# A change to a kernel

A Trainium2 kernel in Tile. Each change is traced through the code before it is run; then its result is given, and at the end why.

## The inputs

From the reference program:

~~~python
D_MODEL = 1024
BATCH = 1
SEQ = 1024
DEPTH = 1
MEM_LEN = 256
CHUNK = 128
SG_GROUPS = 8
SG_GROUP_DIM = 64
SG_WIDTH = SG_GROUPS * SG_GROUP_DIM
MLA_HEADS = 8
MLA_NOPE = 64
MLA_ROPE = 32
MLA_V = 64
MLA_QK = MLA_NOPE + MLA_ROPE
MLA_Q_RANK = 384
MLA_KV_RANK = 256
MLA_WIDTH = MLA_HEADS * MLA_V
MEM_HEADS = 4
MEM_HEAD_DIM = 128
MEM_WIDTH = MEM_HEADS * MEM_HEAD_DIM
N_BRANCH = 3
D_FF = 2816
ROPE_BASE = 10000.0
EPS = 1e-6
Q_BLOCK = 128
NEG = -1e30
COL_U = 0
COL_V = COL_U + SG_WIDTH
COL_CQ = COL_V + SG_WIDTH
COL_CKV = COL_CQ + MLA_Q_RANK
COL_KR = COL_CKV + MLA_KV_RANK
COL_QM = COL_KR + MLA_ROPE
COL_GATE = COL_QM + MEM_WIDTH
IN_COLS = COL_GATE + N_BRANCH * D_MODEL
kernel_name = "hybrid_gated_sgu_mla_memxattn_macaron"
_drawn_inputs = setup_inputs
def setup_inputs(seed: int = 0) -> dict:
    key = jax.random.key(seed)
    ks = iter(jax.random.split(key, 40))
    def nrm(shape, scale):
        return jax.random.normal(next(ks), shape, jnp.float32) * scale
    def gain(n):
        return 1.0 + nrm((DEPTH, n), 0.05)
    L = DEPTH
    d = D_MODEL
    x = nrm((BATCH, SEQ, d), 1.0)
    mem = nrm((BATCH, MEM_LEN, d), 1.0)
    offset = jax.random.randint(next(ks), (BATCH, 1), 0, 1024, dtype=jnp.int32)
    positions = offset + jnp.arange(SEQ, dtype=jnp.int32)[None, :]
    return {
        "x": x,
        "mem": mem,
        "positions": positions,
        "ffn1_norm": gain(d),
        "ffn1_w_gu": nrm((L, d, 2 * D_FF), d ** -0.5),
        "ffn1_w_down": nrm((L, D_FF, d), D_FF ** -0.5),
        "mix_norm": gain(d),
        "w_in": nrm((L, d, IN_COLS), d ** -0.5),
        "b_gate": nrm((L, N_BRANCH * d), 0.02),
        "sg_ln_g": gain(SG_WIDTH),
        "sg_ln_b": nrm((L, SG_WIDTH), 0.02),
        "sg_w": nrm((L, SG_GROUPS, CHUNK, CHUNK), 0.5 * CHUNK ** -0.5),
        "sg_b": 1.0 + nrm((L, SG_GROUPS, CHUNK), 0.1),
        "mla_cq_norm": gain(MLA_Q_RANK),
        "mla_w_uq": nrm((L, MLA_Q_RANK, MLA_HEADS * MLA_QK), MLA_Q_RANK ** -0.5),
        "mla_ckv_norm": gain(MLA_KV_RANK),
        "mla_w_ukv": nrm((L, MLA_KV_RANK, MLA_HEADS * (MLA_NOPE + MLA_V)), MLA_KV_RANK ** -0.5),
        "mla_q_norm": gain(MLA_QK),
        "mla_k_norm": gain(MLA_QK),
        "mem_norm": gain(d),
        "mem_w_kv": nrm((L, d, 2 * MEM_WIDTH), d ** -0.5),
        "mem_q_norm": gain(MEM_HEAD_DIM),
        "mem_k_norm": gain(MEM_HEAD_DIM),
        "w_branch_a": nrm((L, SG_WIDTH, d), SG_WIDTH ** -0.5),
        "w_branch_b": nrm((L, MLA_WIDTH, d), MLA_WIDTH ** -0.5),
        "w_branch_c": nrm((L, MEM_WIDTH, d), MEM_WIDTH ** -0.5),
        "w_out": nrm((L, d, d), d ** -0.5),
        "ffn2_norm": gain(d),
        "ffn2_w_gu": nrm((L, d, 2 * D_FF), d ** -0.5),
        "ffn2_w_down": nrm((L, D_FF, d), D_FF ** -0.5),
    }
def setup_inputs(seed=0):
    import zlib
    import numpy as np
    out = dict(_drawn_inputs(seed))
    spreads = {}
    factors = {'ffn1_norm': 2.752,
     'b_gate': 8.0,
     'sg_ln_g': 53.845,
     'sg_ln_b': 200.0,
     'mla_cq_norm': 8.0,
     'mla_ckv_norm': 8.0,
     'mla_q_norm': 8.0,
     'mla_k_norm': 8.0,
     'mem_norm': 8.0,
     'mem_q_norm': 8.0,
     'mem_k_norm': 8.0,
     'ffn2_norm': 3.354,
     'sg_b': 8.0}
    for name, (base, spread) in spreads.items():
        noise = np.random.default_rng([zlib.crc32(name.encode()), seed]).standard_normal(out[name].shape)
        drawn = base * np.exp(spread * noise) if base else spread * noise
        out[name] = __import__('jax').numpy.asarray(drawn.astype(out[name].dtype))
    for name, factor in factors.items():
        out[name] = (out[name] * factor).astype(out[name].dtype)
    return out
~~~

## The kernel

This version passes the check below. Parts that the changes do not touch are left out, as marked.

~~~python
from contextlib import ExitStack
from itertools import chain
import concourse.bass as bass
import concourse.tile as tile
from concourse import mybir
from concourse._compat import with_exitstack
from concourse.masks import make_identity
F32 = mybir.dt.float32
F32R = mybir.dt.float32r
BF16 = mybir.dt.bfloat16
I32 = mybir.dt.int32
ACT = mybir.ActivationFunctionType
ALU = mybir.AluOpType
AXX = mybir.AxisListType.X
P = 128
D = 1024
S = 1024
DT = D // P
NT = S // P
# ... lines 20 to 23 left out
H = 8
NOPE = 64
ROPE = 32
QK = NOPE + ROPE
VD = 64
QR = 384
KVR = 256
MH = 4
# ... lines 32 to 37 left out
QM = U + SGW // P
CQ = QM + MH
CKV = CQ + QR // P
KR = CKV + KVR // P
UNITS = (KR + 1) // 2
MEM_AT = 8
TIE = 0
class Kernel:
    def __init__(self, ctx, tc, a, out):
        self.tc, self.nc, self.a, self.out, self.last = tc, tc.nc, a, out, None
# ... lines 48 to 50 left out
        self.hp = pool("hp", 16)
# ... lines 52 to 54 left out
        self.ps = pool("ps", 1, space=bass.MemoryType.PSUM)
        self.dram = pool("dram", 1, space=bass.MemoryType.DRAM)
    def h4(self, dt=F32):
        return self.hp.tile([P, 2, 512], dt, name="h4", tag="h", bufs=16)
# ... lines 59 to 61 left out
    def x4(self, dt=F32):
        return self.xp.tile([P, 2, 512], dt, name="x4", tag="x", bufs=10)
    def split_pair(self, room=None):
        return tuple((room or self.x4)(F32R).rearrange("p a w -> p (a w)") for _ in range(2))
    def raw(self, dt=F32):
        return self.wp.tile([P, D], dt, name="raw", tag="raw", bufs=3)
    def wide(self, tag, dt=F32R):
        return self.wp.tile([P, D], dt, name=tag, tag=tag, bufs=5)
    def row(self):
        return self.tp.tile([P, 512], F32, name="t", tag="t", bufs=6)
    def fetch(self, src, rooms=()):
        n, width = src.shape[1:]
        per, rooms = D // width, list(rooms)
        for k0 in range(0, n, per):
            m = min(per, n - k0)
            raw = rooms.pop(0)().rearrange("p a w -> p (a w)") if rooms else self.raw()
            raw = raw[:, :m * width]
            self.nc.sync.dma_start(raw, src[:, k0:k0 + m, :].rearrange("p k w -> p (k w)"))
            yield m, width, raw
    def load(self, src, tiles=None, **kw):
        return self.convert(self.fetch(src), tiles, **kw)
    def convert(self, fetched, tiles=None, pool=(), copy=None):
        out, at = [], 0
        for m, width, raw in fetched:
            hi, lo = tiles() if tiles else (self.wide("whi"), self.wide("wlo"))
# ... lines 87 to 94 left out
    def single(self):
        return self.pm.tile([P, 512], F32, name="one", tag="one", bufs=4)
    def banks(self, name):
        return self.tc.tile_pool(name=name, bufs=1, space=bass.MemoryType.PSUM)
    def bank(self):
        return self.ps.tile([P, 512], F32, name="bank", tag="b", bufs=4)
    def split(self, hi, lo, src, eng=None, copy=None):
        (copy or self.nc.scalar.copy)(hi, src)
        return (eng or self.nc.vector).tensor_tensor(lo, src, hi.bitcast(F32), op=ALU.subtract)
    def split_gain(self, hi, lo, src, g, late=False):
        i = self.nc.scalar.activation(hi, src, ACT.Copy, scale=g)
        if late:
            self.after(i, self.last)
        self.nc.vector.scalar_tensor_tensor(
            lo, in0=src, scalar=g, in1=hi.bitcast(F32), op0=ALU.mult, op1=ALU.subtract
        )
# ... lines 111 to 114 left out
        self.last = mmul(out, s[1], m[0], start=False, stop=last, **kw)
# ... lines 116 to 124 left out
        for _ in range(3):
# ... lines 126 to 145 left out
    def rms(self, ss, n, width):
        return self.drain(self.rms_steps(ss, n, width))
# ... lines 148 to 157 left out
        self.ones = const.tile([P, 1], F32, name="ones")
# ... lines 159 to 200 left out
        half = ROPE // 2
# ... lines 202 to 209 left out
        room = [self.row().rearrange("p (k t f) -> p k t f", k=4, t=NT) for _ in range(2)]
# ... lines 211 to 270 left out
        half = ROPE // 2
        c1, s2, c2, s1 = tabs
# ... lines 273 to 278 left out
        eng.tensor_tensor(r[0], x1, c1, op=ALU.mult)
        eng.tensor_tensor(r[1], x2, s2, op=ALU.mult)
        eng.tensor_tensor(r[2], x2, c2, op=ALU.mult)
        eng.tensor_tensor(r[3], x1, s1, op=ALU.mult)
        eng.tensor_tensor(o1, r[0], r[1], op=ALU.subtract)
        eng.tensor_tensor(o2, r[2], r[3], op=ALU.add)
    def norm_feed(self, acc, x, w, eng=None, late=False):
# ... lines 286 to 291 left out
        (eng or self.nc.vector).tensor_tensor(acc, acc, sq, op=ALU.add)
        return acc
    def token_sums(self, acc, late=False, bank=None):
# ... lines 295 to 302 left out
    def norm_scale(self, r, late=False, bank=None):
        n = r.shape[-1]
        b = (bank or self.bank)()
        for t in range(n):
            i = self.nc.tensor.transpose(
                b[:, t * P:(t + 1) * P], r[:, t:t + 1].to_broadcast([P, P]), self.ident)
            if late and t == 0:
                self.after(i, self.last)
        return b[:, :n * P]
# ... lines 312 to 320 left out
    def norm_put(self, hi, lo, x, g, scale, eng=None):
        self.split(hi, lo, self.norm_rows(x, g, scale), eng)
    def to_feature(self, dst, srcs, gain=None):
# ... lines 324 to 334 left out
        raw = self.raw()
# ... lines 336 to 353 left out
        acc = [None] * 2
# ... lines 355 to 358 left out
        acc = [None] * 2
# ... lines 360 to 363 left out
    def qkv(self, cq, ckv, krs, krr, eps, rc, aside):
        nc, a, tc = self.nc, self.a, self.tc
        half = ROPE // 2
        wq = self.load(a["mla_w_uq"])
        wk = [self.load(a["mla_w_ukv"][g]) for g in range(2)]
        T = 2
# ... lines 370 to 454 left out
    def branches(self, br, yt, sink, halves, rooms=(), first=3):
        nc, a, w, rooms = self.nc, self.a, {}, list(rooms)
# ... lines 457 to 485 left out
        st = self.small.tile([P, 2, 6], F32, name="bn", tag="bn")
# ... lines 487 to 516 left out
        yt, st = [], {}
# ... lines 518 to 565 left out
        nc.vector.tensor_tensor(x, x, r.unsqueeze(2).to_broadcast([P, nh, MD]), op=ALU.mult)
# ... lines 567 to 569 left out
            x = [p.tile([P, D], F32, name=f"{n}_{y}") for y in ("hi", "lo")]
# ... lines 571 to 616 left out
            def turn(i):
                pt = [tuple(self.wide(n).rearrange("p (h q) -> p h q", h=MH) for n in ("whi", "wlo")) for _ in range(2)]
                for k, pr in enumerate(st[i]):
                    for m in range(2):
                        self.to_feature4(
                            tuple(t[:, :, k * P:(k + 1) * P] for t in pt[m]),
                            [pr[:, hh, m * P:(m + 1) * P] for hh in range(MH)])
                st[i] = pt
# ... lines 625 to 661 left out
    def attention(self, vv, before):
        nc, tc = self.nc, self.tc
        scale = QK ** -0.5
        yt, st, qkt, ysum, inv = [], {}, {}, {}, {}
        with tc.tile_pool(name="att", bufs=1) as p:
# ... lines 667 to 719 left out
            def turn(h, j):
                prs, out = st[h, j], []
                for c in range(j + 1):
                    if c % 2 == 0:
                        hi, lo = (self.wide(n).rearrange("p (c q) -> p c q", c=2) for n in ("whi", "wlo"))
                    b = self.bank()
                    order = (2 * c + 1, 2 * c)
                    for s, kk in enumerate(order):
                        for t in range(2):
                            if kk <= 2 * j + t:
                                at = (2 * s + t) * P
                                nc.tensor.transpose(b[:, at:at + P], prs[t][:, kk * P:(kk + 1) * P], self.ident)
                    dst = hi[:, c % 2], lo[:, c % 2]
# ... lines 733 to 739 left out
            def value(h, j):
# ... lines 741 to 747 left out
                rows, other = slice(own, own + VD), slice(VD - own, 2 * VD - own)
# ... lines 749 to 792 left out
        self.pair = {}
# ... lines 794 to 835 left out
    def branch_b(self, yb, mc, w4):
# ... lines 837 to 839 left out
        rooms = iter([self.x4, self.x4, self.raw, self.raw, self.raw, self.h4, self.h4, self.x4])
        rooms2 = iter([w4, w4, w4, self.x4])
        t2, diff = {}, {}
        def put(room, src, j, *names):
            hi, lo = room(F32R), room(F32R)
            self.split(hi, lo, src)
            for i, n in enumerate(names):
                op[n][j] = hi[:, i], lo[:, i]
        def step(j):
            raw = self.wide("wlo", F32)
# ... lines 850 to 852 left out
            hi, lo = self.wide("whi"), self.wide("wlo")
# ... lines 854 to 872 left out
            def first():
                if j % 2 == 0:
                    t2[j // 2] = [next(rooms2)(F32R) for _ in range(2)]
                diff[j], v = self.row(), nc.vector
                v.tensor_tensor(s[1][:, 0], s[1][:, 0], s[0][:, 0], op=ALU.subtract)
                v.tensor_tensor(diff[j], s[1][:, 1], s[1][:, 0], op=ALU.subtract)
                op["t2"][j] = tuple(x[:, j % 2] for x in t2[j // 2])
                self.split(*op["t2"][j], diff[j])
            def second():
                t = diff.pop(j).unsqueeze(1).to_broadcast([P, 2, 512])
                nc.vector.tensor_tensor(s[0], s[0], t, op=ALU.subtract)
                put(self.h4, s[0], j, "t3", "t4")
# ... lines 885 to 892 left out
    def project(self, operands, norm, sink, ffn, load):
# ... lines 894 to 899 left out
        def weights(n, q):
            split = n not in ("s1", "s4")
            raw = [(stage.pop(0) if stage else self.raw)()] if split else [self.wide(x, F32) for x in ("whi", "wlo")]
# ... lines 903 to 911 left out
            if split:
                hi, lo = self.wide("whi"), self.wide("wlo")
                self.split(hi, lo, raw[0])
            else:
                hi, lo = (x.bitcast(F32R) for x in raw)
            two = [x.rearrange("p (c w) -> p c w", c=2) for x in (hi, lo)]
            ws[n, 2 * q], ws[n, 2 * q + 1] = ([x[:, i] for x in two] for i in range(2))
        def product(out, n, u, t, first=False, mid=None):
            while todo and (u % 2 == 0 and todo[0] in ahead[n, u // 2] or (n, u) not in ws):
                weights(*todo.pop(0))
            w = ws.pop((n, u))
            for j in range(4):
                self.mm3(
                    out, tuple(x[:, j * P:(j + 1) * P] for x in w), op[t][j],
                    first and j == 0, j == 3, skip_group_check=True)
                if j == 1 and mid:
                    mid()
        v = nc.vector
        t = norm.t.t
        def add(half, c, b, last=False):
            x = norm.x(half, c)
            v.tensor_tensor(x, x, b, op=ALU.add)
            if last:
                norm.feed(half, c)
                sink(half, c)
        def scale(c):
# ... lines 938 to 943 left out
        def cast(name, p, x):
            hi, lo = (self.h4(F32R) for _ in range(2))
# ... lines 946 to 988 left out
        def close():
# ... lines 990 to 1018 left out
            lo = cast("b22", 0, t[0, 2])
# ... lines 1020 to 1023 left out
            lo = cast("b22", 1, t[0, 3])
# ... lines 1025 to 1028 left out
            lo = cast("t3", 0, t[0, 0])
            times(1)
            lo2 = cast("t3", 1, t[0, 1])
# ... lines 1032 to 1034 left out
            lo()
# ... lines 1036 to 1047 left out
        return close
    def store(self, rows, half, c):
        cols = slice(half * 512, half * 512 + 512)
        n = 1 if half == 1 and c >= DT - 2 else 2
        if n == 1 or c % 2:
            self.nc.sync.dma_start(
                self.out[c - n + 1:c + 1, :, cols].rearrange("c p t -> p c t"),
                rows.t[half, c // 2][:, c % 2 - n + 1:c % 2 + 1])
    def store_end(self, rows, c, e):
        cols = slice(512 + e.start, 512 + e.stop)
        self.nc.sync.dma_start(self.out[c, :, cols], rows(1, c)[:, e])
    def run(self):
        nc, tc, a = self.nc, self.tc, self.a
        x1d, x2d = (self.dram.tile([2, DT // 2, P, 2, 512], F32, name=n) for n in ("x1d", "x2d"))
        def from_input(rows, half, p):
            cols = slice(half * 512, half * 512 + 512)
            nc.sync.dma_start(
                rows.take(half, p), a["x"][2 * p:2 * p + 2, :, cols].rearrange("c p t -> p c t"))
        def keep(dst, rows, half, c):
            if c % 2:
                nc.sync.dma_start(dst[half, c // 2], rows.t[half, c // 2])
        with tc.tile_pool(name="f1", bufs=1) as fp, self.banks("f1ps") as self.pm:
            self.constants()
# ... lines 1071 to 1077 stand in the diff
            next(late)
            rows = Rows(self)
            norm = OpNorm(self, rows, lambda: self.g_mix)
            gates = Gates(self, a["w_in"], fp, norm)
            r0 = self.const.tile([P, 4], F32, name="r0")
            first = norm.first()
            first[1] = lambda: (nc.vector.tensor_copy(r0, norm.r[0]), norm.turn(0))
            def sink(half, c):
                norm.feed(half, c)
                keep(x1d, rows, half, c)
            ffn.down(
                rows, lambda half, p: from_input(rows, half, p), sink,
                gates.schedule(first), late)
            gates.run(x1d, r0)
            self.z = self.sig = gates.z
            self.zparts = gates.parts
        with self.banks("mixps") as self.pm:
            y = self.mixer(norm)
        with tc.tile_pool(name="f2", bufs=1) as fp, self.banks("f2ps") as self.pm:
            rows = Rows(self)
            norm = OpNorm(self, rows, lambda: self.g_ffn2)
            ffn = SwiGLU(self, a["ffn2_w_gu"], a["ffn2_w_down"], fp, norm, 2)
            op = self.branch_b(*y, ffn.w4)
            close = self.project(
                op, norm, lambda half, c: keep(x2d, norm.t, half, c), ffn,
                lambda half, p: nc.sync.dma_start(rows.take(half, p), x1d[half, p]))
            E = mybir.EngineType
            with tc.manual_schedule(engines={E.PE, E.DVE, E.Activation}):
                w = close()
                t1 = [ffn.w4] * 3 + [self.x4]
                ffn.units(
                    (0, 1), w, extra=2, kinds=(self.single, self.single, self.bank, self.bank, self.bank),
                    late=1, turn=3, rooms=lambda dt: t1.pop(0)(dt),
                    opening=[(0, "b22"), (1, "b22"), (0, "t3"), (1, "t3"), (2, "b22"), (2, "t3")])
            ffn.spill(0, self.x4)
            ffn.up(3)
            rows = Rows(self)
            ffn.down(
                rows, lambda half, p: nc.sync.dma_start(rows.take(half, p), x2d[half, p]),
                lambda half, c: self.store(rows, half, c), final=[slice(0, 256), slice(256, 512)])
# ... lines 1118 to 1125 left out
class OpNorm:
    def __init__(self, k, rows, gain, scaled=False):
        self.k, self.x, self.t, self.gain, self.scaled = k, rows, rows, gain, scaled
        self.acc, self.r, self.s, self.op = {}, {}, {}, {}
    def feed(self, half, c, eng=None):
        self.acc[half] = self.k.norm_feed(self.acc.get(half), self.x(half, c), 512, eng)
    def sums(self, half):
        k = self.k
        self.r[half] = k.rms(k.token_sums(self.acc.pop(half), late=k.last is not None), 4, D)
    def turn(self, half):
        k = self.k
        self.s[half] = k.norm_scale(self.r[half], late=k.last is not None)
    def norm(self, half, p):
        t, s, v = self.t.t[half, p], self.s[half], self.k.nc.vector
        if self.scaled:
            v.tensor_tensor(t, t, s.unsqueeze(1).to_broadcast([P, 2, 512]), op=ALU.mult)
            return t
        for k in range(2):
            c = 2 * p + k
            v.scalar_tensor_tensor(
                t[:, k], in0=t[:, k], scalar=self.gain()[:, c:c + 1], in1=s, op0=ALU.mult, op1=ALU.mult)
        return t
    def put(self, name, p, src, room=None):
        k = self.k
        hi, lo = ((room or k.h4)(F32R) for _ in range(2))
        k.split(hi, lo, src)
        self.op.setdefault(name, {})[p] = (hi, lo)
    def first(self):
        return [lambda: self.sums(0), lambda: self.turn(0), lambda: self.part(0), lambda: self.part(1)]
    def part(self, p):
        for piece in self.pieces(p):
            piece()
    def pieces(self, p):
        t, v = self.t.t, self.k.nc.vector
        def rows():
            self.norm(0, 2 + p)
            self.norm(0, p)
        def low():
            v.tensor_tensor(t[0, p], t[0, 2 + p], t[0, p], op=ALU.subtract)
            self.put("t3", p, t[0, p])
        return rows, lambda: self.put("b22", p, t[0, 2 + p]), low
    def t2(self, p):
        t = self.t.t[1, p]
        self.k.nc.vector.tensor_tensor(t, self.t.t[0, p], t, op=ALU.add)
        return t
    def t1(self, p):
        t = self.t.t[0, 2 + p]
        self.k.nc.vector.tensor_tensor(t, t, self.t.t[1, p], op=ALU.subtract)
        return t
    def t4(self, p):
        t = self.t.t[1, 2 + p]
        self.k.nc.vector.tensor_tensor(t, t, self.t.t[1, p], op=ALU.subtract)
        return t
# ... lines 1179 to 1185 stand in the diff
        return self.k.raw(dt).rearrange("p (a w) -> p a w", a=2)
    def fetch(self, f, rooms=None):
        t = [room() for room in rooms or [self.k.x4] * 4]
        for p in range(2):
            self.nc.sync.dma_start(t[p], self.w[f][:, 2 * p:2 * p + 2])
        self.quad[f] = t
    def sums(self, f):
        (a1, a2, sa, sb), v = self.quad[f], self.nc.vector
        a11, a12, a22, a21 = a1[:, 0], a1[:, 1], a2[:, 0], a2[:, 1]
        s2, s1, s3, s4 = sa[:, 0], sa[:, 1], sb[:, 0], sb[:, 1]
        if f in self.summed:
            return
        self.summed.add(f)
        i = v.tensor_tensor(s3, a11, a21, op=ALU.subtract)
        if self.mark is not None:
            self.k.after(i, self.mark)
        v.tensor_tensor(s2, a22, s3, op=ALU.subtract)
        v.tensor_tensor(s4, a12, s2, op=ALU.subtract)
# ... lines 1204 to 1214 stand in the diff
    def product(self, out, w, name, op, first=True, mid=None):
        for j in range(4):
            m = tuple(x[:, j % 2] for x in self.norm.op[op][j // 2])
            s = tuple(x[:, j * P:(j + 1) * P] for x in w[name])
            self.k.mm3(out, s, m, first and j == 0, j == 3, skip_group_check=True)
            if j == 1 and mid:
# ... lines 1221 to 1226 stand in the diff
        pass
    def unit(self, f, after=False, begun=None, w=None):
        k, nc = self.k, self.nc
        if begun is None:
            self.sums(f)
            w = w or {}
            for p in "astl":
                if not (p == "a" and "a11" in w or p == "s" and "s2" in w):
                    w |= self.weights(f, p)
            del self.quad[f]
            a, x, y = (k.single(), k.single(), k.bank()) if after else (k.bank(), k.single(), k.single())
        else:
            x0, y, w, kind = begun
            a, x = kind(), kind()
            w |= self.weights(f, "l")
# ... lines 1242 to 1248 stand in the diff
        self.mark = self.add(v1, p1, x)
        self.product(a, w, "a12", "b21", False)
        self.emit(f, 0, 1, None, a)
        self.product(x, w, "s1", "t1", False)
        v2 = k.row()
        self.add(v2, p1, x)
        if begun is None:
            self.flush()
            self.product(y, w, "s3", "t3")
# ... lines 1258 to 1264 stand in the diff
            self.product(y, w, "a22", "t4", False)
            self.emit(f, 0, 0, v2, x0)
        self.emit(f, 1, 1, v1, y)
    def units(self, fs, w=(), extra=None, kinds=None, late=0, turn=1, rooms=None, then=None, opening=None):
        k, nc, norm = self.k, self.nc, self.norm
        w = dict(w)
        kf, kg, kh, ka, kz = kinds or (k.single, k.bank, None, k.single, k.bank)
        kinds = dict(zip((*fs, extra), (kf, kg, kh)))
        x, y, a, z, p1, v1 = ({} for _ in range(6))
        f, g = fs
        us = (*fs, extra) if extra is not None else fs
        for u in us:
            if u not in w:
                self.sums(u)
                w[u] = self.weights(u, "t")
        def weigh(u, part):
            w[u] |= self.weights(u, part)
        n = 0
        for u in us:
            x[u], y[u] = (kinds[u]() for _ in range(2))
        for i, name in opening or [(i, name) for i in range(len(us)) for name in ("t3", "b22")]:
            u = us[i]
            out, s = (y[u], "s3") if name == "t3" else (x[u], "s4")
            self.product(out, w[u], s, name, mid=(lambda: norm.turn(1)) if opening and n == turn else None)
            if n == late and 1 not in norm.r:
                norm.sums(1)
                weigh(f, "a")
                weigh(g, "a")
            if n == turn and not opening:
                norm.turn(1)
            n += 1
        def put(name, src, rooms=None):
            for p in range(2):
                norm.put(name, p, src[p], rooms)
        b11 = [norm.norm(1, p) for p in range(2)]
        norm.put("b11", 0, b11[0])
        if "a11" not in w[f]:
            weigh(f, "a")
        norm.put("b11", 1, b11[1])
        if "a11" not in w[g]:
            weigh(g, "a")
        b21 = [norm.norm(1, 2 + p) for p in range(2)]
# ... lines 1307 to 1310 left out
        def keep(u):
            p1[u] = k.row()
            nc.scalar.copy(p1[u], a[u])
        t2 = [norm.t2(p) for p in range(2)]
# ... lines 1315 to 1317 left out
        t1 = [norm.t1(0)]
# ... lines 1319 to 1331 left out
        t4 = []
# ... lines 1333 to 1340 left out
        for p, u in enumerate(fs):
            v2 = p1[u]
# ... lines 1343 to 1365 left out
class Gates(Seven):
    def __init__(self, k, w, pool, norm):
        super().__init__(k, w, pool, norm)
        self.z = [k.dram.tile([P, 2, 512], F32, name=f"gate{i}") for i in range(2 * UNITS)]
        split = [*range(QM, CQ)]
        self.parts = {n: tuple(k.dram.tile([P, 2, 512], F32, name=f"{x}{n}") for x in ("zhi", "zlo")) for n in split}
        self.o, self.sums_todo, self.later, self.bank = {}, [], [], None
    def schedule(self, first):
        x4, h4, raw = self.k.x4, self.k.h4, self.raw
        sums, turn = first[:2]
# ... lines 1376 to 1381 left out
    def memory(self, rooms):
# ... lines 1383 to 1386 left out
        acc = None
# ... lines 1388 to 1391 left out
        for d in range(DT):
            if d % 2 == 0:
                x = raws[d // 4][:, d % 4:d % 4 + 2]
                acc = k.norm_feed(acc, x.rearrange("p d m -> p (d m)"), 512)
# ... lines 1396 to 1406 left out
    def memory_out(self, ks, vs, acc):
# ... lines 1408 to 1419 left out
        def turn():
            t = [k.wide(y) for y in ("whi", "wlo")]
            for h in range(0, MH, 2):
                k.to_feature(
                    tuple(y[:, h * ML:(h + 2) * ML] for y in t),
                    [x[:, c, h + i] for i in range(2) for c in range(2)], k.mk_g)
            for i in range(2):
                nc.sync.dma_start(k.mkv["mk"][i], t[i].bitcast(F32))
        self.later += [lambda: None] * 3 + [turn]
    def out_sums(self, u, rooms):
        k, nc = self.k, self.nc
        a1, a2, sa, sb = (t() for t in rooms)
        nc.sync.dma_start(a1.rearrange("p a w -> p (a w)"), k.a["w_out"][u].rearrange("p k w -> p (k w)"))
        nc.sync.dma_start(a2.rearrange("p a w -> p (a w)"), k.a["w_out"][u + 4].rearrange("p k w -> p (k w)"))
        a11, a12, a21, a22 = a1[:, 0], a1[:, 1], a2[:, 0], a2[:, 1]
        s2, s3, s1, s4 = sa[:, 0], sa[:, 1], sb[:, 0], sb[:, 1]
        g = nc.gpsimd.tensor_tensor
        g(s3, a21, a11, op=ALU.subtract)
        g(s2, a22, s3, op=ALU.add)
        g(s4, a12, s2, op=ALU.subtract)
        g(s1, a21, a22, op=ALU.add)
# ... lines 1441 to 1445 left out
    def square_sums(self, n, half, d):
# ... lines 1447 to 1452 left out
        def go():
            for t in range(4 * half, 4 * half + 4):
                at = t * MH + n - QM
# ... lines 1456 to 1465 left out
    def begin(self, f, i, half, row, ps, into=None):
# ... lines 1467 to 1473 left out
        if row is not None:
            self.add(d, row, ps)
            ps = d
# ... lines 1477 to 1497 left out
    def run(self, x1d, r0):
        k, norm, x4, w4 = self.k, self.norm, self.k.x4, self.w4
        last = UNITS - 1
# ... lines 1501 to 1506 left out
        E = mybir.EngineType
        with k.tc.manual_schedule(engines={E.PE, E.DVE, E.Activation}):
            self.units((0, 1), extra=2, kinds=(k.bank, k.single, k.single, k.bank, k.bank), late=1, turn=2)
        with k.tc.manual_schedule(engines={E.PE}):
            for f in range(3, last + 1):
                self.fetch(f, [x4, w4, x4, w4] if (last - f) % 2 else [x4] * 4)
                if f == last:
                    more = k.fetch(k.a["w_v"], [x4, x4])
                    k.w_v = chain([next(more) for _ in range(2)], more)
                    for p in range(2):
                        norm.t.t[0, p] = w4()
                        self.nc.sync.dma_start(norm.t.t[0, p], x1d[0, p])
                    norm.s[0] = k.norm_scale(r0)
# ... lines 1520 to 1522 left out
                turn = [x4, w4, x4, w4], [x4] * 4
                if MEM_AT > f >= MEM_AT - 4:
                    self.out_sums(f - MEM_AT + 4, turn[(last - f + 1) % 2])
                if f == MEM_AT:
                    self.memory(turn[(last - f) % 2] + turn[(last - f + 1) % 2])
                if 2 * f >= CQ and self.bank is not None:
                    self.flush()
                    nc = self.nc
                    nc.vector.tensor_copy(k.zsums, self.bank[:, :NT * MH])
                    self.bank = None
            for p in range(2):
                norm.put("b12", p, norm.t.t[0, p])
class SwiGLU(Seven):
    KT = FT // 2
    def __init__(self, k, w_gu, w_down, pool, norm, n):
        super().__init__(k, w_gu, pool, norm)
        self.w_down, self.hid, self.sg = w_down, {}, {}
        self.td = {
            i: k.dram.tile([P, self.KT, 512], F32, name=f"td{i}_{n}")
            for i in ("b11", "b21", "b22", "t1", "t2", "t3", "t4")}
    def hidden(self, f):
        if f not in self.hid:
            self.hid[f] = self.raw()
        return self.hid[f]
    def gate(self, f, col, sg):
        h = self.hid[f][:, col]
        self.nc.vector.tensor_tensor(h, h, sg, op=ALU.mult)
# ... lines 1550 to 1557 stand in the diff
            def end():
                silu(c, c)
                self.gate(f, 1, c)
            return end
        else:
            self.add(self.hidden(f)[:, 1 - half], row, ps)
            if half == 1:
                return lambda: self.gate(f, 0, self.sg.pop(f))
# ... lines 1566 to 1668 stand in the diff
        ta, tb = (room or self.raw)(), self.w4()
        b11, b12, b21, b22 = h1[:, 1], h1[:, 0], h2[:, 1], h2[:, 0]
        eng = nc.vector if j < 2 else nc.gpsimd
        sub = lambda d, x, y: eng.tensor_tensor(d, x, y, op=ALU.subtract)
        t1, t2, t3, t4 = ta[:, 0], ta[:, 1], tb[:, 0], tb[:, 1]
        sub(t1, b12, b11)
        sub(t2, b22, t1)
        sub(t3, b22, b12)
        sub(t4, b21, t2)
        for n, t in (("b11", b11), ("b21", b21), ("b22", b22), ("t3", t3), ("t1", t1), ("t2", t2), ("t4", t4)):
            nc.sync.dma_start(self.td[n][:, j], t)
    def up(self, first, w=None):
        with self.k.tc.manual_schedule(engines={mybir.EngineType.PE}):
            for f in range(first, FT):
                if f not in self.quad:
# ... lines 1684 to 1690 stand in the diff
        k, nc, KT, x = self.k, self.nc, self.KT, rows
        E = mybir.EngineType
        v = nc.vector
        steps = [range(j, min(j + 2, KT)) for j in range(0, KT, 2)]
        last = len(steps) - 1
        loops = [("a11", "b11"), ("a12", "b21"), ("s2", "t2"), ("s3", "t3"), ("a22", "t4"), ("s1", "t1"), ("s4", "b22")]
        order = [(n, s) for n in range(len(loops)) for s in range(len(steps))]
        quad = [{} for _ in steps]
        ready, split = {}, {}
        def weight(s, name):
            js = steps[s]
            t = (self.w4 if name == "a12" or name == "a21" and s > 3 else k.h4)()[:, :len(js)]
            half, cols = (int(name[2]) - 1), slice(512 * (int(name[1]) - 1), 512 * int(name[1]))
            src = self.w_down[2 * js[0] + half:2 * js[-1] + half + 1:2, :, cols]
            nc.sync.dma_start(t, src.rearrange("j p w -> p j w"))
            quad[s][name] = t
        def operand(n, s):
            js = steps[s]
            t = self.w4()[:, :len(js)]
            nc.sync.dma_start(t, self.td[loops[n][1]][:, js[0]:js[-1] + 1])
            ready[n, s] = t
        parts = [(1, 2), (1, 3), (0, 2), (0, 3), (0, 0), (0, 1), (1, 0), (1, 1)]
        def fetch(n, s):
            if n == 0:
                weight(s, "a11")
            operand(n, s)
            if n == 1:
                weight(s, "a12")
            if n == 0 and s:
                weight(s - 1, "a21")
            if n == 1 and s == 0:
                weight(last, "a21")
            if n == 2:
                weight(s, "a22")
            if parts and (n, s) >= (0, 3):
                load(*parts.pop(0))
        def sums(name, s):
            q = quad[s]
            d, a, b, op = {
                "s3": ("a11", "a11", "a21", ALU.subtract), "s2": (None, "a22", "s3", ALU.subtract),
                "s4": ("a12", "a12", "s2", ALU.subtract), "s1": ("a21", "a21", "a22", ALU.add)}[name]
            t = q[d] if d else self.raw()[:, :len(steps[s])]
            v.tensor_tensor(t, q[a], q[b], op=op)
            q[name] = t
# ... lines 1735 to 1753 left out
        banks, held, copies = None, [], []
        todo = list(order)
        work = {}
        def at(n, s, *fs):
# ... lines 1758 to 1768 left out
        def keep():
            b = banks
            copies.extend(self.raw() for _ in range(2))
            for c in range(4):
                nc.scalar.activation(copies[c // 2][:, c % 2], b[c], ACT.Copy, scale=0.5)
# ... lines 1774 to 1786 left out
        with k.tc.manual_schedule(engines={E.PE, E.SP, E.DVE, E.Activation}):
# ... lines 1788 to 1839 left out
def layout(inputs):
# ... lines 1841 to 1859 left out
    u, v, cq, ckv, kr, qm, gate = np.split(w, ends, 1)
# ... lines 1861 to 1897 left out
~~~

## The check

Each version is built for the chip and then run in the instruction-level simulator with its race detector on. The run must end, and the outputs must be finite and agree with the reference within bounds. A version can fail by a data race, a semaphore race, a deadlock, NaN or inf, wrong values, a read of memory that it has not written, or a refusal by the build. The simulator fills memory that was never written with NaN and refuses most reads of bytes that still belong to an earlier tile. Tile gives a tile its slot at its first write; tiles of one tag take their slots in the order in which the code first writes them, while other ready work may be reordered; a deadlock over slots is found when the kernel is built.

## Change 1, to the kernel above

~~~diff
--- before.py
+++ after.py
@@ -1071,7 +1071,7 @@
             g_ffn1 = self.const.tile([P, DT], F32, name="g_ffn1")
             norm = OpNorm(self, Rows(self), lambda: g_ffn1, True)
             ffn = SwiGLU(self, a["ffn1_w_gu"], a["ffn1_w_down"], fp, norm, 1)
-            ffn.up(3, ffn.start(
+            ffn.up(4, ffn.start(
                 lambda half, p: from_input(norm.t, half, p),
                 lambda: nc.sync.dma_start(g_ffn1, a["ffn1_norm"])))
             late = self.late_constants()
@@ -1179,7 +1179,7 @@
 class Seven:
     def __init__(self, k, w, pool, norm):
         self.k, self.nc, self.norm, self.w, self.pool = k, k.nc, norm, w, pool
-        self.quad, self.mark, self.summed = {}, None, set()
+        self.quad, self.mark, self.summed, self.after = {}, None, set(), None
     def w4(self, dt=F32):
         return self.pool.tile([P, 2, 512], dt, name="w4", tag="w4", bufs=11)
     def raw(self, dt=F32):
@@ -1204,11 +1204,9 @@
         v.tensor_tensor(s1, a21, a22, op=ALU.add)
     def weights(self, f, part):
         k = self.k
-        a1, a2, sa, sb = self.quad[f]
-        src, names = {
-            "a": (a1, ("a11", "a12")), "s": (sa, ("s2", "s1")), "t": (sb, ("s3", "s4")),
-            "l": (a2[:, :1], ("a22",))}[part]
+        at, names = {"a": (0, ("a11", "a12")), "s": (2, ("s2", "s1")), "t": (3, ("s3", "s4")), "l": (1, ("a22",))}[part]
         n = len(names)
+        src = self.quad[f][at][:, :n]
         hi, lo = (k.wide(x).rearrange("p (a w) -> p a w", a=2)[:, :n] for x in ("whi", "wlo"))
         k.split(hi, lo, src)
         return {x: (hi[:, i], lo[:, i]) for i, x in enumerate(names)}
@@ -1221,6 +1219,8 @@
                 mid()
     def add(self, out, x, y):
         return self.nc.vector.tensor_tensor(out, x, y, op=ALU.add)
+    def scaled(self, out, x):
+        return self.nc.vector.tensor_tensor(out, x, self.after, op=ALU.mult)
     def emit(self, *args):
         self.begin(*args)()
     def flush(self):
@@ -1242,7 +1242,10 @@
             del self.quad[f]
         self.product(a, w, "a11", "b11")
         p1 = k.row()
-        nc.scalar.copy(p1, a)
+        if self.after is None:
+            nc.scalar.copy(p1, a)
+        else:
+            self.scaled(p1, a)
         self.flush()
         self.product(x, w, "s2", "t2")
         v1 = k.row()
@@ -1258,7 +1261,7 @@
             self.emit(f, 1, 0, v2, y)
             self.product(x, w, "s4", "b22", False)
             self.flush()
-            self.emit(f, 0, 0, p1, x)
+            self.emit(f, 0, 0, p1, x, p1)
             self.product(y, w, "a22", "t4", False)
         else:
             self.emit(f, 1, 0, v2, y)
@@ -1550,8 +1553,12 @@
     def begin(self, f, i, half, row, ps, into=None):
         silu = lambda out, x: self.nc.scalar.activation(out, x, ACT.Silu)
         if row is None:
-            self.sg[f] = self.k.row()
-            silu(self.sg[f], ps)
+            self.sg[f] = t = self.k.row()
+            if self.after is None:
+                silu(t, ps)
+            else:
+                self.scaled(t, ps)
+                silu(t, t)
         elif i == 0:
             c = self.k.row() if into is None else into
             self.add(c, row, ps)
@@ -1566,103 +1573,248 @@
         return lambda: None
     def start(self, load_x, load_g):
         k, nc, norm, E = self.k, self.nc, self.norm, mybir.EngineType
-        v = nc.vector
-        bank = {0: [k.bank() for _ in range(2)], 1: [k.single() for _ in range(2)]}
-        scale = {}
-        def feed(half, c):
-            norm.feed(half, c)
-            x, g = norm.x(half, c), norm.gain()[:, c:c + 1]
-            if half == 0 and c < 4:
-                v.tensor_scalar(x, x, g, None, op0=ALU.mult)
+        v, g = nc.vector, nc.gpsimd
+        t, us = norm.t.t, range(4)
+        gain = lambda c: norm.gain()[:, c:c + 1]
+        wide = lambda n: k.wide(n).rearrange("p (a w) -> p a w", a=2)
+        w, a, x, y, z, p1, v1 = ({} for _ in range(7))
+        st, acc = [], {}
+        def quad(u, i, room, cut=1):
+            q = self.quad.setdefault(u, [None] * 4)
+            q[i] = room()
+            for e in range(cut):
+                s = slice(2 * e // cut, 2 * (e + 1) // cut)
+                nc.sync.dma_start(q[i][:, s], self.w[u][:, 2 * i:2 * i + 2][:, s])
+        def spare(u, *rooms):
+            self.quad[u][2:] = [r() for r in rooms]
+        def rows(p):
+            hi, lo = (k.h4(F32R) for _ in range(2))
+            norm.op.setdefault(("b11", "b21")[p // 2], {})[p % 2] = hi, lo
+            for e in range(2):
+                k.split_gain(hi[:, e], lo[:, e], t[1, p][:, e], gain(2 * p + e))
+        def weigh(u, part):
+            w.setdefault(u, {}).update(self.weights(u, part))
+        def weigh_first():
+            hi, lo = wide("whi"), wide("wlo")
+            w[0] = {n: (hi[:, i], lo[:, i]) for i, n in enumerate(("a11", "a12"))}
+            for n, src in (("a11", self.quad[0][0][:, 0]), ("a12", self.quad[0][0][:, 1])):
+                yield k.split(*w[0][n], src)
+        def square(half, c, n, eng, add):
+            src = norm.x(half, c)
+            first = half not in acc
+            if first:
+                acc[half] = dst = st[0][:, half]
             else:
-                nc.scalar.activation(x, x, ACT.Copy, scale=g)
-        def rows(half, cs):
-            a1, a2 = self.quad[0]
-            for c in cs:
-                for b, t in zip(bank[half], ((a1, c // 4), (a2, 1 - c // 4))):
-                    w = t[0][:, t[1], c % 4 * P:c % 4 * P + P]
-                    k.last = nc.tensor.matmul(b, w, norm.x(half, c), start=c == 0, stop=c == DT - 1)
-        def keep(half):
-            if not half:
-                scale[2] = self.w4()
-            scale[half] = scale[2][:, half]
-            nc.scalar.copy(scale[half], norm.s[half])
-        def leave(half):
-            if 0 not in self.hid:
-                self.hidden(0)
-            if not half:
-                gate[2] = self.w4()
-            gate[half] = gate[2][:, half]
-            for d, x in zip((gate[half], self.hid[0][:, 1 - half]), bank[half]):
-                nc.scalar.copy(d, x)
-        def finish():
-            for half in range(2):
-                v.tensor_tensor(gate[half], gate[half], scale[half], op=ALU.mult)
-                nc.scalar.activation(gate[half], gate[half], ACT.Silu)
-            for half in range(2):
-                h = self.hid[0][:, 1 - half]
-                v.tensor_tensor(h, h, scale[half], op=ALU.mult)
-            for half in range(2):
-                self.gate(0, 1 - half, gate[half])
-        gate, d = {}, []
-        t = norm.t.t
-        with k.tc.manual_schedule(engines={E.PE, E.DVE, E.Activation, E.SP}):
-            load_x(0, 0)
+                dst = st[1 + n // 2][:, n % 2]
+            if eng is nc.scalar:
+                eng.activation(dst, src, ACT.Square)
+            else:
+                eng.tensor_tensor(dst, src, src, op=ALU.mult)
+            if not first:
+                add.tensor_tensor(acc[half], acc[half], dst, op=ALU.add)
+        def sums(u, *names):
+            (a1, a2, sa, sb), ops = self.quad[u], {}
+            a11, a12, a22, a21 = a1[:, 0], a1[:, 1], a2[:, 0], a2[:, 1]
+            s2, s1, s3, s4 = sa[:, 0], sa[:, 1], sb[:, 0], sb[:, 1]
+            self.summed.add(u)
+            for n in names:
+                o, c, d, op = {
+                    "s3": (s3, a11, a21, ALU.subtract), "s2": (s2, a22, s3, ALU.subtract),
+                    "s4": (s4, a12, s2, ALU.subtract), "s1": (s1, a21, a22, ALU.add)}[n]
+                g.tensor_tensor(o, c, d, op=op)
+        def first(u):
+            a[u] = k.single()
+            self.product(a[u], w[u], "a11", "b11")
+        def copy(u):
+            p1[u] = k.row()
+            nc.scalar.copy(p1[u], a[u])
+        def second(u):
+            self.product(a[u], w[u], "a12", "b21", False)
+        def gate(u):
+            self.sg[u] = self.hidden(u)[:, 0] if u < 3 else k.row()
+            self.scaled(self.sg[u], a[u])
+            nc.scalar.activation(self.sg[u], self.sg[u], ACT.Silu)
+        def both(s):
+            return s.unsqueeze(1).to_broadcast([P, 2, 512])
+        with k.tc.manual_schedule(engines={E.PE, E.DVE, E.Activation, E.SP, E.Pool}):
+            load_x(1, 0)
             load_g()
-            self.fetch(0, [self.w4] * 2)
-            for p in range(1, 4):
-                load_x(0, p)
-            self.fetch(1, [self.w4] * 4)
-            for p in range(4):
-                load_x(1, p)
-            self.fetch(2, [self.w4] * 4)
+            quad(0, 0, self.w4, 2)
+            load_x(1, 1)
+            quad(1, 0, self.w4)
+            load_x(1, 2)
+            quad(2, 0, self.w4)
+            for h, p in ((1, 3), (0, 2), (0, 3), (0, 0), (0, 1)):
+                load_x(h, p)
+            quad(3, 0, k.x4)
+            for u in range(3):
+                quad(u, 1, self.w4)
+            for u in range(3):
+                spare(u, self.w4, self.w4 if u < 2 else k.x4)
+            st += [self.raw() for _ in range(3)]
+            split = weigh_first()
+            rows(0)
+            next(split)
+            rows(1)
+            next(split)
+            weigh(1, "a")
+            rows(2)
+            rows(3)
+            weigh(2, "a")
+            first(0)
+            first(1)
+            first(2)
+            square(1, 0, 0, nc.scalar, g)
+            square(1, 1, 0, nc.scalar, g)
+            copy(0)
+            square(1, 2, 1, nc.scalar, g)
+            square(1, 3, 0, nc.scalar, g)
+            copy(1)
+            for c in range(4, DT):
+                square(1, c, c % 2, nc.scalar, g)
+                square(0, c, 2 + c % 2, v, v)
+            second(0)
+            second(1)
+            for c in range(4, DT):
+                v.tensor_scalar(norm.x(0, c), norm.x(0, c), gain(c), None, op0=ALU.mult)
+            copy(2)
+            weigh(3, "a")
+            first(3)
             for c in range(4):
-                feed(0, c)
-            rows(0, range(4))
-            for c in range(4, DT):
-                feed(0, c)
-                if c % 2:
-                    p = c // 2 - 2
-                    d.append(k.x4())
-                    v.tensor_tensor(d[p], t[0, 2 + p], t[0, p], op=ALU.subtract)
-            norm.sums(0)
-            self.sums(1)
-            rows(0, (4, 5))
-            norm.turn(0)
-            rows(0, (6, 7))
-            t[0, 0], t[0, 1] = d
-            w = {}
+                square(0, c, 2 + c % 2, nc.scalar, v)
+            copy(3)
+            b = k.bank()
+            for h in (1, 0):
+                for i in range(4):
+                    nc.tensor.matmul(
+                        b[:, 4 * h + i:4 * h + i + 1], acc[h][:, i * P:(i + 1) * P], k.ones, start=True, stop=True)
+            for u in range(3):
+                sums(u, "s3", "s2", "s4")
+            r = k.rms(b[:, :8], 8, D)
+            second(2)
+            second(3)
             for c in range(4):
-                feed(1, c)
-            t3, b22 = norm.norm(0, 0), norm.norm(0, 2)
-            rows(1, range(4))
-            w[1] = self.weights(1, "t")
-            for c in (4, 5):
-                feed(1, c)
-            norm.put("t3", 0, t3)
-            norm.put("b22", 0, b22)
-            t3, b22 = norm.norm(0, 1), norm.norm(0, 3)
-            for c in (6, 7):
-                feed(1, c)
-            rows(1, (4, 5))
-            norm.sums(1)
-            norm.put("t3", 1, t3)
-            norm.put("b22", 1, b22)
-            rows(1, (6, 7))
-            norm.turn(1)
-            keep(0)
-            keep(1)
-            leave(0)
-            leave(1)
-            self.sums(2)
-            w[2] = self.weights(2, "t")
-            self.fetch(3)
-            t1 = [self.w4] * 3 + [k.x4]
-            w = self.units((1, 2), w, turn=None, rooms=lambda dt: t1.pop(0)(dt), then=3)
-            finish()
-        self.hid[3] = k.x4()
-        self.fetch(4, [k.x4, self.w4, k.x4, k.x4])
-        return w
+                v.scalar_tensor_tensor(
+                    norm.x(0, c), in0=norm.x(0, c), scalar=gain(c), in1=norm.x(0, 4 + c),
+                    op0=ALU.mult, op1=ALU.subtract)
+            weigh(0, "t")
+            norm.s[0] = k.norm_scale(r[:, :4])
+            norm.s[1] = scale = k.row()
+            nc.scalar.copy(scale, k.norm_scale(r[:, 4:]))
+            self.after = scale
+            for u in range(3):
+                sums(u, "s1")
+            for p in range(2):
+                v.tensor_tensor(t[0, 2 + p], t[0, 2 + p], both(norm.s[0]), op=ALU.mult)
+                norm.put("b22", p, t[0, 2 + p])
+            x[0] = k.bank()
+            self.product(x[0], w[0], "s4", "b22")
+            gate(0)
+            gate(1)
+            weigh(1, "t")
+            x[1] = k.single()
+            self.product(x[1], w[1], "s4", "b22")
+            for p in range(2):
+                v.scalar_tensor_tensor(
+                    t[0, p], in0=t[0, p], scalar=-1.0, in1=both(norm.s[0]), op0=ALU.mult, op1=ALU.mult)
+                norm.put("t3", p, t[0, p])
+                if not p:
+                    weigh(2, "t")
+            quad(3, 1, k.x4)
+            gate(2)
+            gate(3)
+            x[2] = k.single()
+            self.product(x[2], w[2], "s4", "b22")
+            for u in range(4):
+                g.tensor_tensor(p1[u], p1[u], scale, op=ALU.mult)
+            for u in range(3):
+                y[u] = (k.single, k.single, k.bank)[u]()
+                self.product(y[u], w[u], "s3", "t3")
+            def scale_rows(p):
+                for e in range(2):
+                    s = t[1, p][:, e]
+                    v.scalar_tensor_tensor(
+                        s, in0=s, scalar=gain(2 * p + e), in1=scale, op0=ALU.mult, op1=ALU.mult)
+            t2 = []
+            for p in range(2):
+                scale_rows(p)
+                t2.append(norm.t2(p))
+                norm.put("t2", p, t2[p], self.w4)
+                weigh(p, "s")
+            for u in range(2):
+                z[u] = k.bank()
+                self.product(z[u], w[u], "s2", "t2")
+            spare(3, self.w4, self.w4)
+            sums(3, "s3", "s2", "s4", "s1")
+            t1, pair = [self.w4] * 3 + [k.x4], k.x4()
+            for p in range(2):
+                norm.put("t1", p, norm.t1(p), lambda dt: t1.pop(0)(dt))
+            for u in range(2):
+                v1[u] = pair[:, u]
+                self.add(v1[u], p1[u], z[u])
+                self.product(z[u], w[u], "s1", "t1", False)
+            for p in range(2):
+                scale_rows(2 + p)
+                norm.put("t4", p, norm.t4(p), k.x4)
+                weigh(p, "l")
+            def close(u):
+                self.add(v1[u], v1[u], y[u])
+                h = self.hidden(u)[:, 0]
+                v.tensor_tensor(h, v1[u], self.sg.pop(u), op=ALU.mult)
+            def turn(u):
+                c = p1[u]
+                self.add(c, c, x[u])
+                nc.scalar.activation(c, c, ACT.Silu)
+            for u in range(2):
+                self.add(p1[u], p1[u], z[u])
+                self.add(self.hidden(u)[:, 1], p1[u], y[u])
+                self.product(y[u], w[u], "a22", "t4", False)
+                turn(u)
+            weigh(2, "s")
+            weigh(2, "l")
+            z[2] = k.bank()
+            self.product(z[2], w[2], "s2", "t2")
+            for u in range(2):
+                self.gate(u, 1, p1[u])
+                close(u)
+                del self.quad[u]
+            weigh(3, "s")
+            v1[2] = k.row()
+            self.add(v1[2], p1[2], z[2])
+            self.product(z[2], w[2], "s1", "t1", False)
+            z[3] = k.single()
+            self.product(z[3], w[3], "s2", "t2")
+            weigh(3, "t")
+            self.add(p1[2], p1[2], z[2])
+            self.add(self.hidden(2)[:, 1], p1[2], y[2])
+            self.product(y[2], w[2], "a22", "t4", False)
+            turn(2)
+            v1[3] = k.row()
+            self.add(v1[3], p1[3], z[3])
+            self.product(z[3], w[3], "s1", "t1", False)
+            weigh(3, "l")
+            self.gate(2, 1, p1[2])
+            close(2)
+            del self.quad[2]
+            self.hid[3] = k.x4()
+            y[3] = k.single()
+            self.product(y[3], w[3], "s3", "t3")
+            v2 = k.row()
+            self.add(v2, p1[3], z[3])
+            self.fetch(4)
+            self.sums(4)
+            w[4] = self.weights(4, "a")
+            self.product(z[3], w[3], "s4", "b22", False)
+            self.add(self.hidden(3)[:, 1], v2, y[3])
+            self.product(y[3], w[3], "a22", "t4", False)
+            w[4] |= self.weights(4, "s")
+            x[3] = z[3]
+            turn(3)
+            self.gate(3, 1, p1[3])
+            close(3)
+            del self.quad[3]
+        self.spill(0, k.x4)
+        return w[4]
     def spill(self, j, room=None):
         nc = self.nc
         h1, h2 = self.hid.pop(2 * j), self.hid.pop(2 * j + 1)
@@ -1684,7 +1836,7 @@
                     self.fetch(f)
                 self.unit(f, f == first, w=w if f == first else None)
                 if f == first and w:
-                    self.spill(0, self.k.x4)
+                    self.spill(1)
                 if f % 2 and f < FT - 1:
                     self.spill(f // 2)
     def down(self, rows, load, sink, tasks=(), aside=iter(()), ahead=3, final=None):
~~~

### Trace

1. The diff, in its order.
 - `run`: `ffn.up(3, ...)` becomes `ffn.up(4, ...)`.
 - `Seven.__init__`: new field `after = None`.
 - `weights`: indexes `self.quad[f][at][:, :n]` instead of unpacking four tiles.
 - `scaled`: a DVE multiply by `self.after`.
 - `unit`: `p1` is copied, or scaled when `after` is set; `emit(f, 0, 0, p1, x, p1)` passes `into=p1`.
 - `begin` of SwiGLU: the gate is scaled before Silu when `after` is set.
 - `start`: rewritten. Units 0 to 3 run interleaved, x tiles load half 1 first, and tags w4 (11), x (10), h (16), raw (3), t (6), whi/wlo (5 each), one (4) and b (4) are touched. Pool becomes a manually ordered engine.
 - `up`: `spill(0, x4)` moves into `start`; the first unit is followed by `spill(1)`.

2. `weights`. Old map: a is index 0, s index 2, t index 3, l is `a2[:, :1]`, index 1. The new map is the same, with n = 1 for "l". A partly filled quad `[a1, None, None, None]` is now usable for "a". Closed.

3. Algebra. `sums` gives s3 = a11-a21, s2 = a22-s3, s4 = a12-s2, s1 = a21+a22. Products: P1 = a11·b11, a12·b21, s2·t2, s1·t1, s3·t3, s4·b22, a22·t4. Pieces are a = P1 + a12·b21 (gate half), v1 = P1 + s2·t2, then v1 + s3·t3 + a22·t4, and P1 + s2t2 + s1t1 + s4b22, and P1 + s2t2 + s1t1 + s3t3. In `unit` the `begun is None` path has x carrying s2t2 + s1t1 + s4b22, with `emit(f, 0, 0, p1, x, p1)`. In `start`, for u < 2: `add(v1, p1, z)` with z = s2t2; z gains s1t1; `add(p1, p1, z)`; hidden[:,1] = p1 + y (s3t3); y gains a22t4; turn: c = p1 + x (s4b22), Silu; close: v1 + y, times sg. `gate(u,1,p1)` multiplies hidden[:,1] by p1. These pairings match `begin`: i == 0 with half 0 gives Silu and gate column 1, and half 1 of row None gives sg for column 0.

4. Unit 3. z3 = s2t2; `v1 = p1+z`; s1t1 is added; `v2 = p1+z`; then s4b22 joins z3; hidden[:,1] = v2 + y; y gains a22t4; x[3] = z3, and turn adds p1[3] to P(s2t2+s1t1+s4b22). Consistent.

5. Scaling. b11 and b21 are split from x·gain without the rms scale, so a = unscaled P1 + a12b21, and `scaled` multiplies by the scale for half 1. p1 is multiplied by `scale` on Pool. Is the column scale legal here? The operand columns are tokens of half 1, and scale is [P,512] broadcast over partitions, so the products scale by column. For t2 = x0 + x1 with t2 from `norm.t2`: t = t[0,p] + t[1,p]. In the old code t[0,p] was overwritten by t[0,2+p]-t[0,p], that is t3 = b22 - b12. New: t[0,p] = gain·x - x(0,4+c), i.e. b12 - b22 (the upper ones being multiplied by gain earlier), then times -1 times scale gives b22 - b12. t[1,p] is scaled by gain and scale: b11. t2 = t3 + b11, the same as before. t1 reads t[0,2+p] minus t[1,p] = b22 - t2. t4 = t[1,2+p] - t[1,p] = b21 - t2. Consistent.

6. `scaled=True` OpNorm: the old code multiplied the rows by gain first and used `norm` with the scale only; the new code calls no `norm.norm`. Does `self.after` remain set for units 4 and later? `self.after = scale` stays, and `unit` scales p1 and sg with it, while b11 and b21 in `norm.op` stay unscaled. The operands t2, t1, t4, t3 and b22 are scaled. Consistent. The row `scale` thus holds one of six "t" slots for the rest of ffn1's units.

7. Tag t, six slots. Order of first writes in `start`: p1[0], p1[1], p1[2], p1[3] by `copy`, then `k.rms` (lines left out; it may take its own small tiles), then scale (5th), then `gate(3)` row sg[3] (6th); gates 0 to 2 use the hidden tiles. Then v1[0], v1[1] use `pair` (x4). v1[2] is the 7th: it needs a freed slot, p1[0], last read by `gate(0,1,p1[0])`, which stands before `v1[2] = k.row()`. v1[3] is the 8th, in p1[1], freed likewise. v2 is the 9th, in the slot of p1[2], whose last read is `self.gate(2, 1, p1[2])`, before v2. Scale is held. Units 4 onward: p1, v1, v2 and the gate row: four live beside scale, and `into=p1` saves the fifth that `c = self.k.row()` would take. In the older path `emit(f,0,0,...)` allocates a row; now with p1 as output and input elementwise, which is legal. Total five of six at most. The tag closes.

8. PSUM. "one" has four and "b" four. a[0..3] take the four singles. b (sums), norm_scale twice: bank 1, 2, 3; x[0] = bank 4. x[1] = single: a[0]'s slot, freed after `gate(0)`, which precedes it in code. x[2] in a[1]'s. y[0], y[1] are singles in a[2], a[3], read by gate(2), gate(3) earlier. y[2] is a bank: slot of `b`, last read by rms. z[0], z[1] banks: norm_scale slots; norm.s[0] is last read by the b22 and t3 multiplies, and the second by the scalar copy. Banks now x0, y2, z0, z1. z[2] is a bank: needs x[0], last read by `turn(0)`, before it. z[3] single: order of singles is x1, x2, y0, y1; x1 is last read by turn(1). y[3] single: needs x2's slot, last read by `turn(2)`, before it. All closed.

9. Manual order inside one engine. PE order: z[2]'s product follows `turn(0)`'s DVE read; DVE order has `turn` before `weigh(2,"s")`'s split. No engine is ordered against its own later work. ACT: `gate(u)` Silu after DVE `scaled`. No cycle.

10. Tag w4, 11. Quads: first indices three, second three, then sa for three (9), sb for units 0 and 1 (11); unit 2's sb is x4. Full at 11. Next writes: t2 (`norm.put("t2", p, ..., self.w4)`) four tiles, while all eleven are held until `del self.quad`? A release depends on accessors, not on the dict. Which have had last reads? a1 of unit u: read by "a" weights and `sums` s3, s4 (a12). a1 of units 0, 1, 2 are done after s4: three. sb (s3, s4) of units 0 and 1: done after `weigh(u,"t")`: two. So five are free by then, in code before t2's put. t2 takes four. sa (s2, s1) p: read by `weigh(p,"s")`; the second pair of t2 follows. Then `spare(3, w4, w4)`: written by `sums(3)` on Pool, one from the five, the other from sa0, free after weigh(0,"s"). t1 takes three w4 plus one x4: sa1 free, then a2 of 0 and 1 until "l", and sa[2] until "s" of unit 2.

11. Can t1 obtain three w4? Freed: a1 ×3, sb ×2, sa0, sa1 = 7. Needs: t2 4, spare 2, t1 3 = 9. Two short at that point. Remaining holders: a2[0], a2[1], a2[2], sa[2]. Their last reads: a2[u] by `weigh(u,"l")` (a22 also in s2 and s1), which stands after `norm.put("t1")` in the manually ordered Activation and DVE streams. sa[2] is read by `weigh(2,"s")`, later still. Is the count of holders right? Quads 0, 1: a1, a2, sa, sb = 8; quad 2: a1, a2, sa = 3; total 11. t1's first pair is hi w4, lo w4, then hi w4, lo x4.

12. Does the t1 put then wait on a later instruction of its own engine? t1 hi comes from `k.split`, ACT copy, in program order before `weigh(0,"l")`'s ACT copy. The seven freed slots go, in first-write order, to t2 (four), unit 3's sb and sa (two), and the first t1 hi (one). The lo of t1 for p = 0 is a w4 as well, because `t1, pair = [self.w4] * 3 + [k.x4], k.x4()` gives w4 to the first three. Its writer is the DVE subtract in `split`. A free slot then needs one of a2[0], a2[1], a2[2] or sa[2] to be released. Those need `weigh(p, "l")` for p = 0 or 1, or `weigh(2, "s")` and `weigh(2, "l")`, each of which ends in a DVE subtract placed later. With DVE in `manual_schedule(engines={E.PE, E.DVE, E.Activation, E.SP, E.Pool})`, the earlier DVE subtract cannot be passed by the later one. That is a cycle on slots.

13. Could the t2 tiles be released earlier? Their last reader is not in `start`: `norm.op["t2"]` serves every unit up to FT, so no. Could t2 or b11 live elsewhere? `norm.put` uses h4 only without a room; h holds b11 and b21 (8), b22 (4) and t3 (4), 16 of 16, so t2 is in w4 by design. Does unit 2's sb relieve the count? It is already in x4 and was excluded.

14. Tag x for comparison: eight rows (taking `Rows.take`, a left-out line, as x4), a1[3], sb[2] make ten. a2[3] reuses sb[2] after `weigh(2, "t")`, which precedes `quad(3, 1, k.x4)`. t1's x4 and `pair` follow t[0,0] and t[0,1], free after t2. t4's four follow t[0,2], t[0,3], a1[3] and t[1,0]. That tag fits, so only w4 fails.

15. Raw: `st` takes three; `hidden(0..2)` follow after the ones-matmuls have read acc. Fits.

16. Forecast. The arithmetic, PSUM banks, rows and x slots hold. The w4 tag asks for 4 + 9 = 13 live tiles against `bufs=11` at the second t1 tile, and every release needed lies behind it on the same ordered engines. This would be met while the kernel is built, before any value is computed. The residual doubt is the left-out body of `Rows` and the exact meaning of the manual order.

Verdict before the run: it deadlocks (chance of passing: 13 in 100).

### Result

The version deadlocked.

~~~text
DeadlockException: Deadlock detected!
Tile h4_3338 (needed by I-3339, InstDMACopy from kernel.py::1857) is waiting for a slot of tag 'h' of pool 'hp' (bufs=16); all of that tag's slots are held by h4_146, h4_147, h4_156, h4_157, h4_168, h4_169, h4_174, h4_175, h4_388, h4_389, h4_393, h4_394, h4_434, h4_435, h4_443, h4_444.
Tile w4_568 (needed by I-570, InstTensorTensor from kernel.py::103) is waiting for a slot of tag 'w4' (without tag= or offset=, a tile's tag is its name) of pool 'f1' (bufs=11); all of that tag's slots are held by w4_131, w4_133, w4_135, w4_141, w4_514, w4_515, w4_525, w4_526, w4_559, w4_560, w4_567.
If the tiles on a line above must be live at the same time, raise bufs= for their tag or give some of them another tag.
  line 2046, in kernel: with _tile.TileContext(nc, schedule_with_timeline_sim=True) as tc:
~~~

## Trying a fix

Steps 11 and 12 found this. The second line's `w4_568`, needed by I-570, is t1's first lo tile; `w4_131`, `w4_133`, `w4_135` are likely the three a2 tiles and `w4_141` sa[2]. Moving `weigh(p, "l")` ahead of the t1 puts supplies two slots.

~~~diff
--- before.py
+++ after.py
@@ -1742,4 +1742,5 @@
                 norm.put("t2", p, t2[p], self.w4)
                 weigh(p, "s")
+                weigh(p, "l")
             for u in range(2):
                 z[u] = k.bank()
@@ -1757,5 +1758,4 @@
                 scale_rows(2 + p)
                 norm.put("t4", p, norm.t4(p), k.x4)
-                weigh(p, "l")
             def close(u):
                 self.add(v1[u], v1[u], y[u])
~~~

Nine `w4` slots now come free before the third t1 tile, and nine are asked, so 11 of 11 fit. The two l splits need `whi`/`wlo` slots of earlier a and t weights, released by PE products that precede t2; five suffice. The 'h' wait in `down` is likely only a consequence of the stopped units. The main risk is a second fault in `start` that the deadlock hid, among values or left-out lines. Chance of passing: 80 in 100.

The patched version passed the check.

The run confirms that giving unit 0 and 1's `a22` tiles back before t1 ends the deadlock on both tags; the patched version was not run on a chip. The patch cures the fault and leaves the change whole. It changes only the order: on Activation and DVE the second t2 put now stands behind unit 0's `weigh(p, "l")`, and t1 behind both. Which tile each held name stands for remains a reading, rightly marked likely.

## Why change 1 failed

The rule that decides the case is Tile's slot rule together with the manual order: a tile takes its slot at its first write, and on an engine listed in `manual_schedule` the last read that would free a slot cannot pass an earlier instruction waiting for it. The first is stated in the check; the second is read from the code's `manual_schedule` and borne out by the message and the patched run.

Before the change, `self.fetch(3)` put unit 3's four tiles in `x4`, its default room, so no `spare(3, self.w4, self.w4)` drew on `w4`. The build stops while the instructions are being ordered, so no program exists and nothing reaches a chip.

The trace in hindsight. The forecast was right, by the real cause. Steps 10 to 12 decided it. Three steps are false. Step 8 says that z[2] "needs x[0]" and that y[3] "needs x2's slot": the code reads z[0] for the last time in `self.add(p1[u], p1[u], z[u])`, before `turn(0)`, and y[0] and y[1] in `close`, before z[3], so other slots are free there; that the banks fit still holds. Step 9, "No engine is ordered against its own later work": DVE's t1 subtract waited on its own later `weigh` subtracts. Step 16, "13 live tiles against `bufs=11` at the second t1 tile": there the count is 4 + 4 + 2 + 2 = 12; 13 is with the third t1 tile. The message settles the doubt about manual order, and the patched version, with only the two l splits moved, passed. Step 14 rests on the left-out `Rows`, and step 7 on the left-out `rms_steps`.

To carry over. When a change interleaves work under a manual order, walk each tag's first writes against `bufs` and check that no last read needed to free a slot is ordered, directly or through other work, behind the write that waits for that slot; long-lived operands such as t2 do not give theirs back until the later units have read them.
